# A change to a kernel

A Trainium2 kernel in raw Bass for eight cores. Each change is traced through the code before it is run; then its result is given, and at the end why.

## The reference

~~~python
import jax, jax.numpy as jnp
from jax import lax
import numpy as np
D_MODEL = 1024
BATCH = 8
SEQ = 2048
DEPTH = 1
DEC_BATCH = 16
DEC_SEQ = 64
PAST_LEN = 1024
CHUNK = 64
N_HEADS = 16
HEAD_DIM = 64
ATTN_DIM = N_HEADS * HEAD_DIM
CONV_DIM = 1024
CONV_WIDTH = 3
D_FF = 2816
Q_BLOCK = 128
N_MOD = 9
EPS = 1e-6
OFF_Q = 0
OFF_K = OFF_Q + ATTN_DIM
OFF_V = OFF_K + ATTN_DIM
OFF_F = OFF_V + ATTN_DIM
OFF_B = OFF_F + N_HEADS
OFF_C = OFF_B + CONV_DIM
OFF_X = OFF_C + CONV_DIM
OFF_GA = OFF_X + CONV_DIM
OFF_GC = OFF_GA + ATTN_DIM
IN_COLS = OFF_GC + CONV_DIM
MIX_DIM = ATTN_DIM
kernel_name = "fox_shortconv_macaron_adaln_stream"
def rmsnorm(x, g):
    xf = x.astype(jnp.float32)
    y = xf * lax.rsqrt(jnp.mean(xf * xf, axis=-1, keepdims=True) + EPS)
    return (y * g.astype(jnp.float32)).astype(x.dtype)
def modulate(h, shift, scale):
    return h * (1 + scale[:, None, :]) + shift[:, None, :]
def swiglu(h, w_in, w_out):
    a, b = jnp.split(h @ w_in, 2, axis=-1)
    return (jax.nn.silu(a) * b) @ w_out
def fox_attention(q, k, v, logf, past_k, past_v, past_logf):
    B, H, T, _ = q.shape
    P = past_k.shape[2]
    k_all = jnp.concatenate([past_k.astype(k.dtype), k], axis=2)
    v_all = jnp.concatenate([past_v.astype(v.dtype), v], axis=2)
    F = jnp.cumsum(jnp.concatenate([past_logf.astype(jnp.float32), logf], axis=-1), axis=-1)
    k_pos = jnp.arange(P + T)
    q_pos = P + jnp.arange(T)
    Fq = F[..., P:]
    scale = HEAD_DIM ** -0.5
    def attend(args):
        qb, Fqb, qpb = args
        s = jnp.einsum('bhqd,bhkd->bhqk', qb, k_all, preferred_element_type=jnp.float32) * scale
        s = s + (Fqb[..., :, None] - F[..., None, :])
        s = jnp.where(k_pos[None, :] <= qpb[:, None], s, -jnp.inf)
        p = jax.nn.softmax(s, axis=-1)
        return jnp.einsum('bhqk,bhkd->bhqd', p.astype(v_all.dtype), v_all)
    if T <= Q_BLOCK:
        return attend((q, Fq, q_pos))
    nb = T // Q_BLOCK
    qb = q.reshape(B, H, nb, Q_BLOCK, HEAD_DIM).transpose(2, 0, 1, 3, 4)
    Fqb = Fq.reshape(B, H, nb, Q_BLOCK).transpose(2, 0, 1, 3)
    qpb = q_pos.reshape(nb, Q_BLOCK)
    o = lax.map(attend, (qb, Fqb, qpb))
    return o.transpose(1, 2, 0, 3, 4).reshape(B, H, T, HEAD_DIM)
def short_conv(u, past_u, w):
    T = u.shape[1]
    up = jnp.concatenate([past_u.astype(u.dtype), u], axis=1)
    y = w[0] * up[:, 0:T]
    for j in range(1, CONV_WIDTH):
        y = y + w[j] * up[:, j:j + T]
    return y, up[:, -(CONV_WIDTH - 1):]
def encoder_layer(x, c, past_k, past_v, past_logf, past_u,
                  w_ada, b_ada, g_ffn1, w_ffn1_in, w_ffn1_out, g_mix, w_in, b_f,
                  conv_w, w_out, g_ffn2, w_ffn2_in, w_ffn2_out):
    B, T, _ = x.shape
    mod = jax.nn.silu(c) @ w_ada + b_ada
    sh1, sc1, gt1, sh2, sc2, gt2, sh3, sc3, gt3 = jnp.split(mod, N_MOD, axis=-1)
    h = modulate(rmsnorm(x, g_ffn1), sh1, sc1)
    x = x + 0.5 * gt1[:, None, :] * swiglu(h, w_ffn1_in, w_ffn1_out)
    h = modulate(rmsnorm(x, g_mix), sh2, sc2)
    z = h @ w_in
    def heads(a):
        return a.reshape(B, T, N_HEADS, HEAD_DIM).transpose(0, 2, 1, 3)
    q = heads(z[..., OFF_Q:OFF_K])
    k = heads(z[..., OFF_K:OFF_V])
    v = heads(z[..., OFF_V:OFF_F])
    logf = jax.nn.log_sigmoid((z[..., OFF_F:OFF_B] + b_f).astype(jnp.float32)).transpose(0, 2, 1)
    o_attn = fox_attention(q, k, v, logf, past_k, past_v, past_logf)
    o_attn = o_attn.transpose(0, 2, 1, 3).reshape(B, T, ATTN_DIM)
    u = z[..., OFF_C:OFF_X] * z[..., OFF_X:OFF_GA]
    conv_y, new_u = short_conv(u, past_u, conv_w)
    o_conv = z[..., OFF_B:OFF_C] * conv_y
    m = (jax.nn.sigmoid(z[..., OFF_GA:OFF_GC]) * o_attn
         + jax.nn.sigmoid(z[..., OFF_GC:IN_COLS]) * o_conv)
    x = x + gt2[:, None, :] * (m @ w_out)
    h = modulate(rmsnorm(x, g_ffn2), sh3, sc3)
    x = x + 0.5 * gt3[:, None, :] * swiglu(h, w_ffn2_in, w_ffn2_out)
    return x, k, v, logf, new_u
def setup_inputs(seed: int = 0) -> dict:
    key = jax.random.key(seed)
    ks = jax.random.split(key, 24)
    f32 = jnp.float32
    nrm = lambda k, s, sc: jax.random.normal(k, s, f32) * sc
    gain = lambda k, s: 1.0 + 0.05 * jax.random.normal(k, s, f32)
    return {
        "x_prompt": nrm(ks[0], (BATCH, SEQ, D_MODEL), 1.0),
        "x_sample": nrm(ks[1], (DEC_BATCH, DEC_SEQ, D_MODEL), 1.0),
        "cache_k": nrm(ks[2], (DEPTH, DEC_BATCH, N_HEADS, PAST_LEN, HEAD_DIM), 1.0),
        "cache_v": nrm(ks[3], (DEPTH, DEC_BATCH, N_HEADS, PAST_LEN, HEAD_DIM), 1.0),
        "cache_logf": jax.nn.log_sigmoid(2.5 + jax.random.normal(ks[4], (DEPTH, DEC_BATCH, N_HEADS, PAST_LEN), f32)),
        "state_conv": nrm(ks[5], (DEPTH, DEC_BATCH, CONV_WIDTH - 1, CONV_DIM), 1.0),
        "c_prompt": nrm(ks[6], (BATCH, D_MODEL), 1.0),
        "c_sample": nrm(ks[7], (DEC_BATCH, D_MODEL), 1.0),
        "w_ada": nrm(ks[8], (DEPTH, D_MODEL, N_MOD * D_MODEL), D_MODEL ** -0.5),
        "b_ada": nrm(ks[9], (DEPTH, N_MOD * D_MODEL), 0.02),
        "g_ffn1": gain(ks[10], (DEPTH, D_MODEL)),
        "w_ffn1_in": nrm(ks[11], (DEPTH, D_MODEL, 2 * D_FF), D_MODEL ** -0.5),
        "w_ffn1_out": nrm(ks[12], (DEPTH, D_FF, D_MODEL), D_FF ** -0.5),
        "g_mix": gain(ks[13], (DEPTH, D_MODEL)),
        "w_in": nrm(ks[14], (DEPTH, D_MODEL, IN_COLS), D_MODEL ** -0.5),
        "b_f": jax.random.uniform(ks[15], (DEPTH, N_HEADS), f32, 1.0, 4.0),
        "conv_w": nrm(ks[16], (DEPTH, CONV_WIDTH, CONV_DIM), CONV_WIDTH ** -0.5),
        "w_out": nrm(ks[17], (DEPTH, MIX_DIM, D_MODEL), MIX_DIM ** -0.5),
        "g_ffn2": gain(ks[18], (DEPTH, D_MODEL)),
        "w_ffn2_in": nrm(ks[19], (DEPTH, D_MODEL, 2 * D_FF), D_MODEL ** -0.5),
        "w_ffn2_out": nrm(ks[20], (DEPTH, D_FF, D_MODEL), D_FF ** -0.5),
        "g_final": gain(ks[21], (D_MODEL,)),
    }
def reference(x_prompt, x_sample, cache_k, cache_v, cache_logf, state_conv, c_prompt, c_sample,
              w_ada, b_ada, g_ffn1, w_ffn1_in, w_ffn1_out, g_mix, w_in, b_f, conv_w, w_out,
              g_ffn2, w_ffn2_in, w_ffn2_out, g_final):
    Bp = x_prompt.shape[0]
    empty_kv = jnp.zeros((Bp, N_HEADS, 0, HEAD_DIM), x_prompt.dtype)
    empty_f = jnp.zeros((Bp, N_HEADS, 0), jnp.float32)
    zero_u = jnp.zeros((Bp, CONV_WIDTH - 1, CONV_DIM), x_prompt.dtype)
    xp, xs = x_prompt, x_sample
    kp, vp, fp, up, ksm, vsm, fsm, usm = [], [], [], [], [], [], [], []
    for l in range(DEPTH):
        w = (w_ada[l], b_ada[l], g_ffn1[l], w_ffn1_in[l], w_ffn1_out[l], g_mix[l], w_in[l], b_f[l],
             conv_w[l], w_out[l], g_ffn2[l], w_ffn2_in[l], w_ffn2_out[l])
        xp, k_, v_, f_, u_ = encoder_layer(xp, c_prompt, empty_kv, empty_kv, empty_f, zero_u, *w)
        kp.append(k_); vp.append(v_); fp.append(f_); up.append(u_)
        xs, k_, v_, f_, u_ = encoder_layer(xs, c_sample, cache_k[l], cache_v[l], cache_logf[l],
                                           state_conv[l], *w)
        ksm.append(k_); vsm.append(v_); fsm.append(f_); usm.append(u_)
    y_prompt = rmsnorm(xp, g_final)
    y_sample = rmsnorm(xs, g_final)
    return (y_prompt, y_sample,
            jnp.stack(kp), jnp.stack(vp), jnp.stack(fp), jnp.stack(up),
            jnp.stack(ksm), jnp.stack(vsm), jnp.stack(fsm), jnp.stack(usm))
~~~

## The kernel

This version passes the check below. Parts that the changes do not touch are left out, as marked.

~~~python
import struct
import numpy as np
import concourse.bass as bass
import concourse.mybir as mybir
from concourse.bass_utils import run_bass_kernel_spmd
from contextlib import ExitStack
F32 = mybir.dt.float32
BF16 = mybir.dt.bfloat16
AF = mybir.ActivationFunctionType
ALU = mybir.AluOpType
NCORES = 8
D = 1024
NT = 2176
NPR = 2048
# ... lines 15 to 29 left out
MASKVAL = -30000.0
NSLOT = 8
def bfpair(v):
    hi = struct.unpack("<I", struct.pack("<f", v))[0] >> 16
    return struct.unpack("<f", struct.pack("<I", hi << 16 | hi))[0]
# ... lines 35 to 45 left out
    def mark(self, key):
        self.count += self.step
        self.value[key] = self.count
        return self.h, self.step
# ... lines 50 to 56 left out
    def wait_ge(self, sig, key):
        if self.dry:
            return
        v = sig.at(key)
        if self.met.get(sig.name, 0) < v:
            self.met[sig.name] = v
            self.e.wait_ge(sig.h, v)
# ... lines 64 to 73 left out
        self.add = add
# ... lines 75 to 94 left out
def make_plan():
    plan = []
    def add(k, **kw):
        kw["k"] = k
        plan.append(kw)
# ... lines 100 to 168 left out
        bank = nbank[tb] = stat_bank()
# ... lines 170 to 185 left out
    def pop_mods(m):
        for _ in range(m):
            if modq:
                modq.pop(0)()
# ... lines 190 to 201 left out
    def out_phase(ph, nk, norm=None, p=None, after_x=None, order=ALL):
# ... lines 203 to 208 left out
        for tb in order:
            for mo in range(8):
                bank = cnt["out"] % 4
                cnt["out"] += 1
                add("out", ph=ph, tb=tb, mo=mo, bank=bank, free=list(emptied[bank]))
# ... lines 214 to 254 left out
    def ada_slice(q):
        bank = (4, 5, 6, 4)[q]
        add("ada_slice", q=q, bank=bank, free=list(emptied[bank]))
        emptied[bank] = [("dve", ("ada_slice", q))]
    def first_mm(q):
        for k in (2 * q, 2 * q + 1):
            add("first", i=k)
# ... lines 262 to 277 left out
    many = lambda what, lo, hi: [(what, k) for k in range(lo, hi)]
# ... lines 279 to 303 left out
    def ada_kind(kind):
        bank = stat_bank()
        add("ada", kind=kind, bank=bank, free=list(emptied[bank]))
# ... lines 307 to 322 left out
    rot = {"s": 0, "o": 0, "p": 0, "pt": 0, "stg": 0, "stx": 0, "ob": 0}
# ... lines 324 to 330 left out
    def later(n, fn):
        due.append((gs[0] + n, fn))
    def tick():
        gs[0] += 1
        i = 0
        while i < len(due):
            if due[i][0] <= gs[0]:
                due.pop(i)[1]()
            else:
                i += 1
    def flush():
        while due:
# ... lines 343 to 355 left out
    def proj_units(w, c, g, half, tb, evict, mark=None, last=False):
        box = {}
        cost = 4 * TBS[tb][1] / 512.0
        def u1():
            box["b"] = nxt_of("p", p_banks)
            add("proj", w=w, c=c, g=g, half=half, tb=tb, part=0, bank=box["b"], free=list(emptied[box["b"]]))
        def u2():
            add("proj", w=w, c=c, g=g, half=half, tb=tb, part=1, bank=box["b"], free=[])
            if last:
                ring.done(("in", c, g), ("proj", w, c, tb))
            held.add(box["b"])
            later(1, lambda: (evict(box["b"]), held.discard(box["b"])))
# ... lines 368 to 376 left out
    def v_units(c, tg, last=False):
        tiles = list(range(tg * 4, min(17, tg * 4 + 4)))
        box = {}
        def evict():
            b = box["b"]
# ... lines 382 to 384 left out
        def fin():
            if last:
                ring.done(("in", c, 0), ("vp", c, tg))
            held.add(box["b"])
            later(1, lambda: (evict(), held.discard(box["b"])))
        def u1():
            box["b"] = nxt_of("p", p_banks)
            add("vproj", c=c, tg=tg, tiles=tiles[0:2], bank=box["b"], free=list(emptied[box["b"]]),
                end=len(tiles) <= 2)
            if len(tiles) <= 2:
                fin()
        def u2():
            add("vproj", c=c, tg=tg, tiles=tiles[2:], bank=box["b"], free=[], end=True)
# ... lines 398 to 417 left out
    def conv_units(c):
        units = []
        for tb in range(5):
# ... lines 421 to 430 left out
            def ev_g(b, tb=tb):
                add("cg_out", c=c, tb=tb, bank=b, first=(c, tb) not in attn_done,
# ... lines 433 to 437 left out
            units += proj_units("x", c, 2, 1, tb, ev_x, last=lst)
            units += proj_units("b", c, 3, 1, tb, ev_b)
            units += proj_units("g", c, 3, 0, tb, ev_g, last=lst)
        return units
    def kv_units(c):
        units = []
        for tb in range(5):
            units += k_units(c, tb)
# ... lines 446 to 451 stand in the diff
    def new_step(c):
        n = step_no["n"]
        step_no["n"] += 1
        last_step[c] = n
        return n
    ob_after = {}
    def ob_next():
        x_ = rot["ob"] % 2
        rot["ob"] += 1
        return x_
    def exp_of(n, st, **kw):
        t = st["pt"] = rot["pt"] % 4
        rot["pt"] += 1
        add("exp", n=n, pt=t, bank=st["b"], after=pt_after.get(t), **kw)
        emptied[st["b"]] = [("act", ("exp", n))]
    def prompt_steps(c, qb, hh, obx):
        nt_ = 4 * qb + 4
        steps = []
        box = {}
        for i in range(nt_):
            lo = max(i - 4 * qb, 0) * 128
            st = {}
            def S(i=i, lo=lo, st=st):
                n = st["n"] = new_step(c)
# ... lines 476 to 489 stand in the diff
                        obx["x"] = ob_next()
                    x_ = obx["x"]
                    add("fin", c=c, qb=qb, hh=hh, n=st["n"], bank=box["o"], ob=x_, after=ob_after.get(x_))
                    emptied[box["o"]] = [("dve", ("fin", c, qb, hh))]
                    if hh == 1:
                        later(3, lambda: transpose_out(c, qb, x_, 4))
            steps.append(((512 - lo) / 512.0 + 0.25, S, E, V))
        return steps
    def sample_steps(c, s, obx):
        steps = []
        box = {}
        for part in range(3):
            st = {}
            def S(part=part, st=st):
                n = st["n"] = new_step(c)
                st["b"] = nxt_of("s", S_BANKS)
                add("SS", n=n, c=c, s=s, part=part, bank=st["b"], free=list(emptied[st["b"]]))
                last_sample[c] = n
            def E(part=part, st=st):
                exp_of(st["n"], st, lo=0, hi=512 if part < 2 else 128)
            def V(part=part, st=st):
                if part == 0:
                    box["o"] = nxt_of("o", O_BANKS)
                    box["free"] = list(emptied[box["o"]])
                add("SV", n=st["n"], c=c, s=s, part=part, pt=st["pt"], bank=box["o"],
                    free=box["free"] if part == 0 else [])
                pt_after[st["pt"]] = ("V", st["n"])
                if part == 2:
                    if s == 0:
                        obx["x"] = ob_next()
                    x_ = obx["x"]
                    add("sfin", c=c, s=s, n=st["n"], bank=box["o"], ob=x_, after=ob_after.get(x_))
                    emptied[box["o"]] = [("dve", ("sfin", c, s))]
                    if s == 1:
                        later(5, lambda: transpose_out(c, 4, x_, 1))
            steps.append((1.0 if part < 2 else 0.4, S, E, V))
        return steps
    def transpose_out(c, tb, x_, nt_):
        b = nxt_of("p", p_banks)
        add("tr", c=c, tb=tb, ob=x_, nt=nt_, bank=b, free=list(emptied[b]))
        ob_after[x_] = ("tr", c, tb)
        held.add(b)
        later(1, lambda: (gate_out(c, tb, b), held.discard(b)))
    def gate_out(c, tb, b):
        while ("ga", c, tb) not in marks:
            side_one()
        assert (c, tb) in ga_evicted, (c, tb)
        add("gate_out", c=c, tb=tb, bank=b, first=(c, tb) not in conv_done)
# ... lines 538 to 540 left out
    def side_one():
        cost, fn = side_q.pop(0)
# ... lines 543 to 559 left out
    def f_block(tb):
        bank = nxt_of("p", p_banks)
        add("f", tb=tb, bank=bank, free=list(emptied[bank]))
# ... lines 563 to 610 left out
    for c in range(8):
        xb = {}
        for qb in range(4):
            obx = {}
            for hh in range(2):
                all_steps += [(c,) + s_ for s_ in prompt_steps(c, qb, hh, obx)]
            if qb == 0:
                for s in range(2):
                    all_steps += [(c,) + s_ for s_ in sample_steps(c, s, xb)]
                all_steps.append((c, 0.0, None, None, lambda c=c: (cache_loads(c + 1) if c < 7 else None)))
# ... lines 621 to 642 left out
    for n in range(-LA, N):
        if n >= 0:
            c = all_steps[n][0]
            if c != ncur:
                while side_q:
# ... lines 648 to 657 left out
        if m_ < N:
            c2, w2, S_, E_, V_ = all_steps[m_]
            if m_ > 0 and all_steps[m_ - 1][0] != c2:
                while side_q:
                    tick()
                    side_one()
                tick()
            if S_ is not None:
                S_()
                E_()
        if n < 0:
            continue
        c, w, S_, E_, V_ = all_steps[n]
        done_w += w
# ... lines 672 to 680 stand in the diff
    flush()
    add("conv_state")
    for tb in (2, 3, 4):
        add("x_back", tb=tb, after=last_step[7])
    ring.done("kc", ("V", last_sample[7]))
    out_phase(2, 8, norm=lambda tb, i: n_mod(2, tb, i), p=2, order=MID)
    for q in range(4):
        ring.done(("wout", q), ("out", 2, 3, 7))
# ... lines 689 to 710 left out
def build_program():
# ... lines 712 to 743 left out
    with ExitStack() as ctx:
# ... lines 745 to 748 left out
        RG = sb("RG", [128, 11 * NT], BF16)
# ... lines 750 to 757 left out
        ident_bf = sb("ident_bf", [128, 128], BF16)
        maskneg = sb("maskneg", [128, 128], BF16)
# ... lines 760 to 773 left out
        PB = [ctx.enter_context(nc.psum_tensor("pb%d" % i, [128, 512], F32)) for i in range(8)]
# ... lines 775 to 793 left out
        CH = 16384
        q_aug = [rxb(0, 2 * NT).rearrange("p (h t) -> p h t", h=2),
                 rxb(2 * CH, 2 * NT).rearrange("p (h t) -> p h t", h=2)]
        v_ext = [rxb(8704, 17 * 132).rearrange("p (i h d) -> p i h d", i=17, h=2),
                 rxb(2 * CH + 8704, 17 * 132).rearrange("p (i h d) -> p i h d", i=17, h=2)]
        k_aug = [rxb(CH, 2 * NT).rearrange("p (h t) -> p h t", h=2),
# ... lines 800 to 813 left out
        PT = [RG[:, 8 * NT + i * 512:8 * NT + (i + 1) * 512] for i in range(4)]
# ... lines 815 to 866 left out
        pe_done = sem("pe_done")
        act_done = sem("act_done")
        dve_done = sem("dve_done")
        pool_done = sem("pool_done")
# ... lines 871 to 891 left out
        signals = [pe_done, act_done, dve_done, pool_done, c_in, const_in, wf_in, fcd_out, lf_out, row_first, row_rest,
                   kc_in, vst_in, y_out, cv_out, *slot_in, *ada_in, *x_in, *lfc_in, *x_spilled, *fd_out,
                   *row_in, *kcrow_in, *stg_out.values()]
        def tensor_program(pe):
            mm = pe.e.matmul
            def bank_free(t):
                for who, key in t["free"]:
# ... lines 899 to 903 left out
            for t in plan:
                k = t["k"]
                if k == "stat":
                    p, tb, b = t["p"], t["tb"], t["bank"]
                    n = TBS[tb][1]
                    pe.wait_ge(pool_done, "ones")
                    bank_free(t)
                    if t["summed"]:
                        pe.wait_ge(pool_done, ("add", p, tb, 7))
                        ins = mm(PB[b][:, 0:n], lhsT=ones_bf[:], rhs=SQS[tb % 2][:, 0:n], start=True, stop=True)
                    else:
# ... lines 915 to 919 left out
                        for i in range(8):
                            ins = mm(PB[b][:, 0:n], lhsT=ones_bf[:], rhs=SQB[i][:, 0:n], start=i == 0, stop=i == 7)
                    ins.then_inc(*pe_done.mark(("stat", p, tb)))
                elif k == "ada_slice":
# ... lines 924 to 927 left out
                    for i_, kind in enumerate((1, 0)):
                        v = ada_early(kind, q).rearrange("p (j k n) -> p j k n", j=2, k=8)
                        for j2 in range(2):
                            o = i_ * 6 + j2 * 3
                            for i in range(8):
                                ins = mm(PB[b][:, o:o + 3], lhsT=v[:, j2, i, :], rhs=CSB[:, i * 3:i * 3 + 3],
                                         start=i == 0, stop=i == 7)
                    ins.then_inc(*pe_done.mark(("ada_slice", q)))
                elif k == "ada":
                    kind, b = t["kind"], t["bank"]
                    bank_free(t)
                    for q in range(4):
# ... lines 940 to 942 left out
                        for j2 in range(2):
                            jj = 2 * q + j2
                            for i in range(8):
                                ins = mm(PB[b][:, jj * 3:jj * 3 + 3], lhsT=v[:, j2, i, :],
                                         rhs=CSB[:, i * 3:i * 3 + 3], start=i == 0, stop=i == 7)
                    ins.then_inc(*pe_done.mark(("ada", kind)))
                elif k == "first":
# ... lines 950 to 953 left out
                    for j in range(2):
                        v = wtile(("w1i", j))
                        for a in range(2):
                            ins = mm(PB[2 * a + j][:, 0:512], lhsT=v[:, a, i, :], rhs=H[:, i, 0:512],
                                     start=i == 0, stop=i == 7)
                    ins.then_inc(*pe_done.mark(("first", i)))
                elif k == "ffn":
# ... lines 961 to 965 left out
                    for a, b, free in ((0, n_ % 2, t["free_a"]), (1, 2 + n_ % 2, t["free_b"])):
                        for who, key in free:
                            pe.wait_ge(done[who], key)
                        for i in range(8):
                            ins = mm(PB[b][:, 0:n], lhsT=v[:, a, i, :], rhs=H[:, i, t0:t0 + n],
                                     start=i == 0, stop=i == 7)
                        ins.then_inc(*pe_done.mark(("ffab"[0:2] + "ab"[a], n_)))
                elif k == "out":
# ... lines 974 to 985 left out
                    for q in range(nk):
                        o = (q % 2) * 1024 + mo * 128
                        ins = mm(PB[b][:, 0:n], lhsT=WS[slot_of[tiles[q // 2]]][:, o:o + 128],
                                 rhs=src[:, q, t0:t0 + n], start=q == 0, stop=q == nk - 1)
                    ins.then_inc(*pe_done.mark(("out", ph, tb, mo)))
                elif k == "proj":
# ... lines 992 to 997 left out
                    for i in range(4 * t["part"], 4 * t["part"] + 4):
                        ins = mm(PB[b][:, 0:n], lhsT=v[:, t["half"], i, :], rhs=H[:, i, t0:t0 + n],
# ... lines 1000 to 1002 left out
                elif k == "vproj":
# ... lines 1004 to 1008 left out
                    for ti in t["tiles"]:
                        qi = ti - tg * 4
                        for i in range(8):
                            ins = mm(PB[b][:, qi * 128:(qi + 1) * 128], lhsT=H[:, i, ti * 128:(ti + 1) * 128],
                                     rhs=v[:, 1, i, :], start=i == 0, stop=i == 7)
                    if t["end"]:
                        ins.then_inc(*pe_done.mark(("vp", c, tg)))
                elif k == "f":
# ... lines 1017 to 1021 left out
                    for i in range(8):
                        ins = mm(PB[b][0:16, 0:n], lhsT=wfv[:, i, :], rhs=H[:, i, t0:t0 + n],
                                 start=i == 0, stop=i == 7)
                    ins.then_inc(*pe_done.mark(("f", tb)))
                elif k == "S":
                    c, qb, hh, i, lo, b = t["c"], t["qb"], t["hh"], t["i"], t["lo"], t["bank"]
                    st = c % 2
                    q0 = qb * 512
                    pe.wait_ge(dve_done, ("k", c, i // 4))
                    if c == 0:
                        pe.wait_ge(act_done, ("q", c, qb))
                        pe.wait_ge(row_first, "k")
                        if qb > 0:
                            pe.wait_ge(row_rest, "k")
                    else:
                        pe.wait_ge(dve_done, ("q", c, qb))
# ... lines 1038 to 1058 stand in the diff
                    qc = NPR + SQ * s
                    if c == 0:
                        pe.wait_ge(act_done, ("q", c, 4))
                        pe.wait_ge(row_rest, "k")
                    else:
                        pe.wait_ge(dve_done, ("q", c, 4))
                        pe.wait_ge(row_in[c % 2], ("k", c))
                    bank_free(t)
                    if part < 2:
                        pe.wait_ge(kc_in, c)
                        pe.wait_ge(kcrow_in[s], c)
                        for i in range(4):
                            for hh in range(2):
                                o = (i * 2 + hh) * 64
                                ins = mm(PB[b][:, o:o + 64],
                                         lhsT=kc_aug[0:68, s, hh, (part * 4 + i) * 128:(part * 4 + i + 1) * 128],
                                         rhs=qa[0:68, hh, qc:qc + SQ], start=True, stop=True)
                    else:
                        pe.wait_ge(dve_done, ("k", c, 4))
                        for hh in range(2):
                            mm(PB[b][:, hh * 64:(hh + 1) * 64], lhsT=ka[0:68, hh, NPR:NPR + 128],
                               rhs=qa[0:68, hh, qc:qc + SQ], start=hh == 0, stop=False, skip_group_check=True)
                        ins = mm(PB[b][:, 0:128], lhsT=ident_bf[:], rhs=mask2[:, s * 128:(s + 1) * 128],
                                 start=False, stop=True, skip_group_check=True)
                    ins.then_inc(*pe_done.mark(("S", t["n"])))
                elif k == "SV":
                    c, s, part, b = t["c"], t["s"], t["part"], t["bank"]
                    bank_free(t)
                    if part < 2:
                        pe.wait_ge(dve_done, ("vc", c))
                        pe.wait_ge(act_done, ("exp", t["n"]))
                        for i in range(4):
                            ins = mm(PB[b][:, 0:132], lhsT=PT[t["pt"]][:, i * 128:(i + 1) * 128],
                                     rhs=vc_ext[:, s, part * 4 + i, :, :].rearrange("p h d -> p (h d)"),
                                     start=part == 0 and i == 0, stop=False)
                    else:
                        pe.wait_ge(dve_done, ("v", c, 4))
                        pe.wait_ge(act_done, ("exp", t["n"]))
                        ins = mm(PB[b][:, 0:132], lhsT=PT[t["pt"]][:, 0:128],
                                 rhs=v_ext[c % 2][:, 16, :, :].rearrange("p h d -> p (h d)"), start=False, stop=True)
                    ins.then_inc(*pe_done.mark(("V", t["n"])))
                elif k == "tr":
# ... lines 1101 to 1104 left out
                    for j in range(t["nt"]):
                        ins = pe.e.transpose(pv[:, j * 128:(j + 1) * 128], OB[t["ob"]][:, j, :], ident_bf[:])
                    ins.then_inc(*pe_done.mark(("tr", c, tb)))
        def scalar_program(act):
            actv = act.e.activation
            for t in plan:
# ... lines 1111 to 1114 left out
                elif k == "sq":
# ... lines 1116 to 1125 left out
                    if t["sqf"] is not None:
                        act.wait_ge(pool_done, t["sqf"])
                    actv(out=SQB[i][:, 0:n], in_=xt(i, tb), func=AF.Square).then_inc(*act_done.mark(("sq", p, tb, i)))
                elif k == "sum":
# ... lines 1130 to 1132 left out
                    if t["after"] is not None:
                        act.wait_ge(pool_done, t["after"])
# ... lines 1135 to 1145 left out
                elif k == "mod":
# ... lines 1147 to 1149 left out
                    for (lo, ln_, seq_) in segs(tb):
                        ins = actv(out=H[:, i, t0 + lo:t0 + lo + ln_], in_=TW[t["t"]][:, lo:lo + ln_], func=AF.Identity,
                                   bias=mod_ap(SH_OF[p], i, seq_), scale=1.0)
                    ins.then_inc(*act_done.mark(("mod", p, tb, i)))
                elif k == "first_out":
                    act.wait_ge(pe_done, ("first", 7))
# ... lines 1156 to 1177 left out
                elif k == "q_out":
# ... lines 1179 to 1184 left out
                    for hh in range(2):
                        ins = actv(out=q_aug[c % 2][0:64, hh, t0:t0 + n], in_=PB[b][hh * 64:(hh + 1) * 64, 0:n],
# ... lines 1187 to 1228 left out
                elif k == "exp":
                    lo, hi = t["lo"], t["hi"]
# ... lines 1231 to 1233 left out
                    actv(out=PT[t["pt"]][:, lo:hi], in_=PB[t["bank"]][:, lo:hi], func=AF.Exp).then_inc(
                        *act_done.mark(("exp", t["n"])))
        def vector_program(dve):
            v = dve.e
            def own(key):
                dve.wait_ge(dve_done, key)
            for t in plan:
# ... lines 1241 to 1264 left out
                elif k == "ada":
# ... lines 1266 to 1268 left out
                    ins = v.tensor_tensor(out=MOD[:, sl24], in0=PB[b][:, 0:24], in1=BADA[:, sl24], op=ALU.add)
                    if kind in ADA_OF:
# ... lines 1271 to 1273 left out
                        ins = v.scalar_tensor_tensor(
# ... lines 1275 to 1283 left out
                elif k == "mod":
                    p, tb, i, b = t["p"], t["tb"], t["i"], t["bank"]
                    x_ = xt(i, tb)
# ... lines 1287 to 1294 left out
                    for (lo, ln_, seq_) in segs(tb):
                        ins = v.scalar_tensor_tensor(
                            out=TW[t["t"]][:, lo:lo + ln_], in0=x_[:, lo:lo + ln_], scalar=der_ap(A_OF[p], i, seq_),
                            in1=PB[b][:, lo:lo + ln_], op0=ALU.mult, op1=ALU.mult)
# ... lines 1299 to 1318 left out
                elif k == "csum":
# ... lines 1320 to 1324 left out
                    if s == 1:
                        dve.wait_ge(pool_done, ("csplit", 0, hf))
# ... lines 1327 to 1332 left out
                elif k == "resid":
                    ph, tb, mo, b = t["ph"], t["tb"], t["mo"], t["bank"]
                    x_ = xt(mo, tb)
# ... lines 1336 to 1345 left out
                    for (lo, ln_, seq_) in segs(tb):
                        ins = v.scalar_tensor_tensor(
# ... lines 1348 to 1351 left out
                elif k == "final":
                    tb, i, b = t["tb"], t["i"], t["bank"]
                    n = TBS[tb][1]
                    x_ = xt(i, tb)
# ... lines 1356 to 1360 left out
                elif k == "k_out":
# ... lines 1362 to 1370 left out
                    for hh in range(2):
                        ins = v.tensor_copy(out=k_aug[c % 2][0:64, hh, t0:t0 + n],
                                            in_=PB[b][hh * 64:(hh + 1) * 64, 0:n])
                    ins.then_inc(*dve_done.mark(("k", c, tb)))
                elif k == "v_out":
# ... lines 1376 to 1379 left out
                    v.tensor_copy(
                        out=v_ext[c % 2][:, tb * 4:tb * 4 + nt_, :, 0:64],
                        in_=PB[b][:, 0:nt_ * 128].rearrange("p (i h d) -> p i h d", i=nt_, h=2)).then_inc(
                        *dve_done.mark(("v", c, tb)))
                elif k == "q_out":
# ... lines 1385 to 1389 left out
                    if c == 1:
                        dve.wait_ge(pool_done, ("f_split", 4))
                    for hh in range(2):
                        ins = v.tensor_scalar(
                            out=q_aug[c % 2][0:64, hh, t0:t0 + n], in0=PB[b][hh * 64:(hh + 1) * 64, 0:n],
                            scalar1=0.125, scalar2=None, op0=ALU.mult)
                    ins.then_inc(*dve_done.mark(("q", c, tb)))
                elif k == "cx_out":
                    c, tb, b = t["c"], t["tb"], t["bank"]
                    t0, n = TBS[tb]
                    if tb == 0:
                        dve.wait_ge(const_in, "conv")
                        if c == 0:
                            dve.wait_ge(pool_done, ("f_split", 4))
                            dve.wait_ge(pool_done, "u_pad")
# ... lines 1405 to 1433 left out
                elif k == "cb_out":
# ... lines 1435 to 1438 left out
                    if tb < 4:
                        ins = v.tensor_tensor(out=T_M[:, 0:n], in0=PB[b][:, 0:n], in1=T_CY[:, 0:n], op=ALU.mult)
                    else:
                        ins = v.tensor_tensor(
# ... lines 1443 to 1446 left out
                elif k == "cg_out":
# ... lines 1448 to 1455 left out
                    if t["first"]:
# ... lines 1457 to 1467 left out
                elif k == "gate_out":
# ... lines 1469 to 1477 left out
                    if t["first"]:
# ... lines 1479 to 1489 left out
                elif k == "fin":
                    c, qb, hh, b = t["c"], t["qb"], t["hh"], t["bank"]
                    ov = PB[b][:, 0:264].rearrange("p (j d) -> p j d", j=4)
                    rr = (qb + hh) % 2
                    rc = REC[:, rr * 4:rr * 4 + 4]
                    dve.wait_ge(pe_done, ("V", t["n"]))
                    v.reciprocal(out=rc, in_=ov[:, :, 64]).then_inc(*dve_done.mark(("rec", c, qb, hh)))
                    if hh == 0:
                        dve.wait_ge(x_spilled[2], 0)
                        dve.wait_ge(pool_done, ("f_split", 4))
                        if t["after"] is not None:
                            dve.wait_ge(pe_done, t["after"])
                    own(("rec", c, qb, hh))
                    v.tensor_tensor(out=OB[t["ob"]][:, :, hh * 64:(hh + 1) * 64], in0=ov[:, :, 0:64],
                                    in1=rc.unsqueeze(2).to_broadcast([128, 4, 64]), op=ALU.mult).then_inc(
                        *dve_done.mark(("fin", c, qb, hh)))
                elif k == "sfin":
                    c, s, b = t["c"], t["s"], t["bank"]
                    rc = REC[:, s * 4:s * 4 + 2]
                    dve.wait_ge(pe_done, ("V", t["n"]))
# ... lines 1510 to 1551 left out
                elif k == "vc_out":
                    c = t["c"]
                    dve.wait_ge(vst_in, c)
                    dve.wait_ge(pool_done, "vc_rows")
                    if t["after"] is not None:
                        dve.wait_ge(pe_done, ("V", t["after"]))
                    v.tensor_copy(out=vc_ext[:, :, :, :, 0:64], in_=VST).then_inc(*dve_done.mark(("vc", c)))
        def gpsimd_program(pool):
            g = pool.e
            last = [None]
            def own():
                if last[0] is not None:
                    pool.wait_ge(pool_done, last[0])
            def end(ins, key):
                ins.then_inc(*pool_done.mark(key))
                last[0] = key
            def split(src, rest, parts, n, key):
                own()
                end(g.tensor_copy(out=parts[:, 0, 0:n], in_=src), (*key, 0))
                own()
                end(g.tensor_tensor(out=rest[:, 0:n], in0=src, in1=parts[:, 0, 0:n], op=ALU.subtract), (*key, 1))
                own()
                end(g.tensor_copy(out=parts[:, 1, 0:n], in_=rest[:, 0:n]), (*key, 2))
                own()
                end(g.tensor_tensor(out=parts[:, 2, 0:n], in0=rest[:, 0:n], in1=parts[:, 1, 0:n],
                                    op=ALU.subtract), key)
            for t in plan:
# ... lines 1579 to 1593 left out
                elif k == "consts":
                    end(g.memset(ones_bf[:], 1.0), "ones")
                    own()
                    end(g.memset(zer_bf[:], 0.0), "zer")
                    own()
                    end(g.affine_select(out=ident_bf[:], in_=zer_bf[:], pattern=[[-1, 128]], compare_op=ALU.not_equal,
                                        fill=1.0, base=0, channel_multiplier=1), "ident")
                    own()
                    end(g.affine_select(out=maskneg[:], in_=zer_bf[:], pattern=[[1, 128]], compare_op=ALU.is_ge,
                                        fill=MASKVAL, base=0, channel_multiplier=-1), "maskneg")
                    for hh in range(2):
# ... lines 1605 to 1607 left out
                        end(g.tensor_copy(out=m0, in_=maskneg[:, 0:64]), ("mask2", 0, hh))
                        own()
                        end(g.affine_select(out=m1, in_=zer_bf[:, 0:64], pattern=[[1, 64]], compare_op=ALU.is_ge,
                                            fill=MASKVAL, base=64, channel_multiplier=-1), ("mask2", 1, hh))
                        own()
                        end(g.affine_select(out=m1, in_=m1, pattern=[[0, 64]], compare_op=ALU.is_ge, fill=MASKVAL,
                                            base=-64, channel_multiplier=1), ("mask2", 2, hh))
                    g.dma_start(out=WF[:], in_=w_f).then_inc(*wf_in.mark(0))
                    pool.wait_ge(x_in[1], 0)
                elif k == "sum":
# ... lines 1618 to 1626 left out
                    end(g.tensor_tensor(out=o[:, 0:n], in0=SQF[0][:, 0:n], in1=SQF[t["s"]][:, 0:n], op=ALU.add),
# ... lines 1628 to 1634 left out
                elif k == "const_rows":
                    st = t["st"]
                    if st == 0:
                        pool.wait_ge(x_spilled[0], 0)
                        pool.wait_ge(x_spilled[1], 0)
                        pool.wait_ge(act_done, ("mod", 1, 1, 7))
                    else:
                        for i in (2, 3):
                            pool.wait_ge(x_spilled[i], 0)
                        for i in range(4):
                            pool.wait_ge(stg_out[("x", i)], (("ks", 0, 2), ("vs", 0, 2), ("ks", 0, 3), ("vs", 0, 3))[i])
                        pool.wait_ge(act_done, ("mod", 1, 3, 7))
                        pool.wait_ge(dve_done, ("flf", 4))
                    own()
                    end(g.memset(q_aug[st][64:68, :, :].bitcast(F32), bfpair(1.0)), ("q_one", st))
                    own()
                    end(g.memset(k_aug[st][64:68, :, :].bitcast(F32), bfpair(-1.0)), ("k_one", st))
                    own()
                    end(g.memset(v_ext[st][:, :, :, 64:66].bitcast(F32), bfpair(2.0)), ("v_one", st))
                elif k == "kc_rows":
                    pool.wait_ge(pe_done, ("out", 1, 3, 7))
                    own()
                    end(g.memset(kc_aug[64:68, :, :, :].bitcast(F32), bfpair(-1.0)), "kc_one")
                    own()
                    end(g.memset(U[:, 0:2], 0.0), "u_pad")
                elif k == "vc_rows":
                    own()
                    pool.wait_ge(act_done, ("sqf", 1, 3, 7))
                    end(g.memset(vc_ext[:, :, :, :, 64:66].bitcast(F32), bfpair(2.0)), "vc_rows")
                elif k == "cache_in":
                    c = t["c"]
                    if t["after"] is not None:
                        pool.wait_ge(pe_done, ("V", t["after"]))
                        pool.wait_ge(dve_done, ("vc", c - 1))
                    own()
# ... lines 1670 to 1675 stand in the diff
                    if tb == 0:
                        pool.wait_ge(x_spilled[2], 0)
                        pool.wait_ge(act_done, ("mod", 1, 2, 7))
                    pool.wait_ge(dve_done, ("ff", tb))
                    split(FFA[:, t0:t0 + n], FR, FHA[:, :, t0:t0 + n], n, ("f_split", tb))
                    own()
                    g.dma_start(out=fd[:, :, t0:t0 + n].rearrange("r h t -> h r t"),
                                in_=FHA[:, :, t0:t0 + n]).then_inc(*fd_out[tb > 0].mark(tb))
                elif k == "row_in" and t["c"] == 0:
                    lo, hi = (0, 512) if t["part"] == 0 else (512, NT)
# ... lines 1686 to 1692 left out
                    g.dma_start(out=q_aug[0][64:65, :, lo:hi], in_=fd[0:1, 0:2, lo:hi]).then_inc(*sig.mark("q"))
                    g.dma_start(out=k_aug[0][65:68, :, lo:hi], in_=fd[:, 0:2, lo:hi]).then_inc(*sig.mark("k"))
        def sync_program(sp):
            s_ = sp.e
            for t in plan:
# ... lines 1698 to 1723 left out
                elif k == "csum":
                    s, hf = t["s"], t["hf"]
                    sp.wait_ge(pool_done, ("csplit", s, hf))
# ... lines 1727 to 1745 left out
                elif k == "cache_in":
                    c = t["c"]
                    sp.wait_ge(fcd_out, (1, 1))
                    sp.wait_ge(pool_done, "kc_one")
                    if t["after"] is not None:
                        sp.wait_ge(pe_done, ("V", t["after"]))
# ... lines 1752 to 1754 left out
                elif k == "row_in" and t["c"] > 0:
# ... lines 1756 to 1759 left out
                    sp.wait_ge(pool_done, ("v_one", 1))
                    if t["after"] is not None:
                        sp.wait_ge(pe_done, ("V", t["after"]))
                    s_.dma_start(out=q_aug[st][64:65, :, :], in_=fd[0:1, 2 * c:2 * c + 2, :]).then_inc(
                        *row_in[st].mark(("q", c)))
                    s_.dma_start(out=k_aug[st][65:68, :, :], in_=fd[:, 2 * c:2 * c + 2, :]).then_inc(
                        *row_in[st].mark(("k", c)))
                elif k == "x_back":
                    tb = t["tb"]
                    sp.wait_ge(x_spilled[tb], 0)
                    sp.wait_ge(pe_done, ("V", t["after"]))
# ... lines 1771 to 1818 left out
def _prep(x_prompt, x_sample, cache_k, cache_v, cache_logf, state_conv, c_prompt, c_sample,
# ... lines 1820 to 1838 left out
    for c in range(8):
        for g in groups:
            t = np.stack([wk[:, :, o + c * 128:o + (c + 1) * 128] for o in g], axis=0)
            parts.append(t.transpose(2, 0, 1, 3).reshape(128, 2048))
# ... lines 1843 to 1853 left out
    for c in range(NCORES):
# ... lines 1855 to 1867 left out
        in_maps.append(m)
    return in_maps
def _assemble(R):
    y_prompt = np.empty((8, NPR, D), np.float32)
    y_sample = np.empty((16, SQ, D), np.float32)
    k_prompt = np.empty((1, 8, 16, NPR, 64), np.float32)
    v_prompt = np.empty((1, 8, 16, NPR, 64), np.float32)
    logf_prompt = np.empty((1, 8, 16, NPR), np.float32)
# ... lines 1876 to 1880 left out
    for c in range(NCORES):
# ... lines 1882 to 1889 left out
        y_prompt[c] = y[:NPR]
        k_prompt[0, c] = kk[:, :NPR]
        v_prompt[0, c] = vv[:, :NPR]
        logf_prompt[0, c] = lf[:, :NPR]
        conv_prompt[0, c] = cv[0]
        for s in range(2):
            sl = slice(NPR + SQ * s, NPR + SQ * (s + 1))
# ... lines 1897 to 1910 left out
~~~

## The check

Each version is built for the chip and then run in the instruction-level simulator with its race detector on. The run must end, and the outputs must be finite and agree with the reference within bounds. A version can fail by a data race, a semaphore race, a deadlock, NaN or inf, wrong values, a read of memory that it has not written, or a refusal by the build. The simulator fills memory that was never written with NaN and refuses most reads of bytes that still belong to an earlier tile.

## Change 1, to the kernel above

~~~diff
--- before.py
+++ after.py
@@ -446,6 +446,7 @@
             units += v_units(c, tb, last=(tb == 4))
         return units
     pt_after = {}
+    held_back = []
     step_no = {"n": 0}
     last_step = {}
     last_sample = {}
@@ -476,14 +477,27 @@
                 st["b"] = nxt_of("s", S_BANKS)
                 add("S", n=n, c=c, qb=qb, hh=hh, i=i, lo=lo, diag=i >= 4 * qb, bank=st["b"],
                     free=list(emptied[st["b"]]))
-            def E(lo=lo, st=st):
+            def E(i=i, lo=lo, st=st):
                 exp_of(st["n"], st, lo=lo, hi=512)
+                if i >= 4 * qb:
+                    add("mask", n=st["n"], pt=st["pt"], lo=lo)
             def V(i=i, lo=lo, st=st):
                 if i == 0:
                     box["o"] = nxt_of("o", O_BANKS)
                     box["free"] = list(emptied[box["o"]])
-                add("V", n=st["n"], c=c, qb=qb, hh=hh, i=i, lo=lo, pt=st["pt"], bank=box["o"],
-                    free=box["free"] if i == 0 else [])
+                jd = lo // 128
+                if i < 4 * qb:
+                    add("V", n=st["n"], c=c, qb=qb, hh=hh, i=i, js=range(4), pt=st["pt"], bank=box["o"],
+                        first=i == 0, masked=False, end=True, free=box["free"] if i == 0 else [])
+                    pt_after[st["pt"]] = ("V", st["n"])
+                    return
+                if jd < 3:
+                    add("V", n=st["n"], c=c, qb=qb, hh=hh, i=i, js=range(jd + 1, 4), pt=st["pt"], bank=box["o"],
+                        first=i == 0, masked=False, end=False, free=box["free"] if i == 0 else [])
+                held_back.append(lambda: V_masked(i, jd, st))
+            def V_masked(i, jd, st):
+                add("V", n=st["n"], c=c, qb=qb, hh=hh, i=i, js=[jd], pt=st["pt"], bank=box["o"],
+                    first=False, masked=True, end=True, free=[])
                 pt_after[st["pt"]] = ("V", st["n"])
                 if i == nt_ - 1:
                     if hh == 0:
@@ -672,9 +686,13 @@
         target = csum[c] * min(1.0, done_w / (wsum[c] * 0.97))
         while side_q and done_c + side_q[0][0] * 0.5 <= target:
             done_c += side_one()
+        while held_back:
+            held_back.pop(0)()
         V_()
         if c < 7 and (n == 6 or (n > 8 and all_steps[n - 6][0] != c and all_steps[n - 5][0] == c)):
             row_loads(c + 1)
+    while held_back:
+        held_back.pop(0)()
     while side_q:
         tick()
         side_one()
@@ -1038,21 +1056,23 @@
                         pe.wait_ge(row_in[st], ("k", c))
                     bank_free(t)
                     ins = mm(PB[b][:, lo:512], lhsT=k_aug[st][0:68, hh, i * 128:(i + 1) * 128],
-                             rhs=q_aug[st][0:68, hh, q0 + lo:q0 + 512], start=True, stop=not t["diag"])
-                    if t["diag"]:
-                        ins = mm(PB[b][:, lo:lo + 128], lhsT=ident_bf[:], rhs=maskneg[:], start=False, stop=True)
+                             rhs=q_aug[st][0:68, hh, q0 + lo:q0 + 512], start=True, stop=True)
                     ins.then_inc(*pe_done.mark(("S", t["n"])))
                 elif k == "V":
-                    c, qb, hh, i, lo, b = t["c"], t["qb"], t["hh"], t["i"], t["lo"], t["bank"]
+                    c, qb, hh, i, b = t["c"], t["qb"], t["hh"], t["i"], t["bank"]
                     pe.wait_ge(dve_done, ("v", c, i // 4))
                     bank_free(t)
-                    pe.wait_ge(act_done, ("exp", t["n"]))
+                    if t["masked"]:
+                        pe.wait_ge(pool_done, ("mask", t["n"]))
+                    else:
+                        pe.wait_ge(act_done, ("exp", t["n"]))
                     ov = PB[b][:, 0:264].rearrange("p (j d) -> p j d", j=4)
-                    for j in range(lo // 128, 4):
+                    for j in t["js"]:
                         ins = mm(ov[:, j, 0:65], lhsT=PT[t["pt"]][:, j * 128:(j + 1) * 128],
-                                 rhs=v_ext[c % 2][:, i, hh, 0:65], start=i == 0 and j == 0, stop=i == 4 * qb + j,
-                                 skip_group_check=True)
-                    ins.then_inc(*pe_done.mark(("V", t["n"])))
+                                 rhs=v_ext[c % 2][:, i, hh, 0:65], start=t["first"] and j == t["js"][0],
+                                 stop=i == 4 * qb + j, skip_group_check=True)
+                    if t["end"]:
+                        ins.then_inc(*pe_done.mark(("V", t["n"])))
                 elif k == "SS":
                     c, s, part, b = t["c"], t["s"], t["part"], t["bank"]
                     qa, ka = q_aug[c % 2], k_aug[c % 2]
@@ -1670,6 +1690,11 @@
                     g.dma_start(out=kc_aug[0:64, :, :, :].rearrange("p s h t -> p (s h t)"),
                                 in_=kcT[c * 64:(c + 1) * 64, :]).then_inc(*kc_in.mark(c))
                     g.dma_start(out=SCR[:, 0:2048], in_=vc[c * 128:(c + 1) * 128, :]).then_inc(*vst_in.mark(c))
+                elif k == "mask":
+                    pt = PT[t["pt"]][:, t["lo"]:t["lo"] + 128]
+                    pool.wait_ge(act_done, ("exp", t["n"]))
+                    end(g.affine_select(out=pt, in_=pt, pattern=[[1, 128]], compare_op=ALU.is_ge, fill=0.0, base=0,
+                                        channel_multiplier=-1), ("mask", t["n"]))
                 elif k == "f_sum":
                     tb = t["tb"]
                     t0, n = TBS[tb]
~~~

### Trace

1. Hunks in order.
 - `held_back = []`: a planner list of deferred closures.
 - `E`: adds a plan item `mask` after `exp` when `i >= 4 * qb`; touches `PT`, `pool_done`.
 - `V`: full tiles keep four products; a diagonal tile splits into columns `jd+1..3` and a deferred `V_masked` for `jd`; touches the O bank, `pt_after`, `fin`, `ob_after`.
 - Main loop: `held_back` drains before each `V_()`, and once after the loop.
 - PE `S`: the `ident_bf` x `maskneg` matmul goes; `stop=True`.
 - PE `V`: waits `("mask", n)` on `pool_done` or `("exp", n)` on `act_done`; start moves to the first `j` of `js`; the increment comes only with `end`.
 - Pool: `affine_select` in place on `PT[pt][:, lo:lo+128]`, fill 0.0.

2. Closures. `held_back.append(lambda: V_masked(i, jd, st))` captures locals of one `V` call. `V_masked` is rebound on each loop trip, but beside its parameters its body takes from `prompt_steps` only `box`, `obx`, `c`, `qb`, `hh`, `nt_`, which are constant per call of `prompt_steps`. The late binding is harmless.

3. Mask polarity. The partition is the key, the free index the query. The condition is `0 - p + x >= 0`, so entries with query at or after key stay and the rest become 0. This is the pattern that built `maskneg`. `PT` is SBUF (`RG`), so Pool may touch it, and the bf16 in-place form already occurs for `mask2`.

4. Accumulation, `qb=0`. `i=0`, `jd=0`: `js=range(1,4)`, `first=True`, start at `j=1`. The Trainium skill (PSUM) states that `first_mm` clears the bits of the whole 2 KiB bank over the written quadrants, so columns of `j=0` have clear bits. The deferred `j=0` product with start false then overwrites. `i=1`: `js=2,3` add, then masked `j=1` adds to the tile-0 product. `i=3`: `jd=3`, no first part, only masked `j=3`. For `qb=3`, `i=0` starts at `j=0` as before, and tile 15 supplies only `j=3`. Each `(i, j)` pair with `j >= jd` occurs once. The sums are complete, the bank order sound.

5. Disjoint columns. Does the undeferred part read while Pool writes? At `i=1`, `qb=0`, Pool writes columns 128..255 and PE reads 256..511. At `jd=3` there is no undeferred part. The deferred product waits `("mask", n)`, and the mask waits `("exp", n)`. That chain covers the bytes.

6. Semaphore on Pool. `mask` has no `own()`; could its increment pass an earlier one? Each Q7 core takes instructions in order, and an instruction completes once all eight have done their share, so completion counts rise in order. Successive masks touch different `PT` slots unless the slot was recycled through `V`. The keys `("mask", n)` differ from `("mask2", ...)`. No ambiguous wait shows.

7. Cycles. Pool sits in plan order; `cache_in` waits `("V", after)` of a sample step, which is not deferred. At a chunk change, side work is issued before the drain, so an eviction waiting on the last `V` of the previous chunk could precede that `V` in the plan. PE would have to need that eviction before it reached the deferred product, and evictions come one tick later through `later(1, ...)`. The waits of `v_out` are left out. No printed line makes a cycle.

8. Output banks. `fin` is now planned at the next iteration, before that iteration's `V_()` takes `box["free"]`. So `emptied[box["o"]]` is set before the next O bank is claimed. For the last step the drain after the loop does the same, ahead of `flush()` and `x_back`. `fin` waits `("V", n)`, marked only by the `end` part, which is last on the in-order PE. This closes.

9. `PT` recycling. `exp_of` takes slot `rot["pt"] % 4` and waits `pt_after.get(t)`, which must name the step four uses earlier. At iteration `n` the look-ahead plans step `n + LA` first, while the deferred `V` of step `n-1` enters the plan later in that iteration. With `LA = 2`, step `n+2` reuses the slot of `n-2`, already planned. With `LA = 3` it reuses the slot of `n-1`; on a diagonal step `pt_after` would still name `n-5`, and the exp would be unordered with the deferred read and the mask. The line that sets `LA` is left out, so this stays possible, not shown.

10. What `exp` now receives. Before, masked scores had -30000 added before the exponential, giving 0. Now `AF.Exp` runs on the raw diagonal tile and writes bf16 to `PT`. How large can a masked score be? The term is `Fq - Fk`, which for key after query equals the sum of `-logf` over the positions between, always positive, up to 127 of them. No row maximum is subtracted; the printed `exp` has only `func=AF.Exp`.

11. Size of that sum. `logf = log_sigmoid(z + b_f)`, `b_f` uniform in 1..4. The modulation has standard deviation near 0.6 (`silu(c)` has mean square about 0.36), so `z` has about 1.3 in all; about 0.6 of it, from the shift, is constant over a sequence for one head. A head with `b_f` near 1.2 and a shift of -0.6 has centre 0.6; with token spread near 1.2, mean `-logf` is about 0.6. Over 127 positions that is 76, with a spread near 7 per tile, and 16 diagonal tiles per head raise the largest to near 88. The scaled dot product adds a few units. With centre 0.3 the mean is about 0.7, giving 89 before any spread.

12. How many heads. The chance that `b_f` plus the shift falls below about 0.6 is near 3 per cent, and there are 8 x 16 prompt heads, so about four are expected. float32 and bf16 exponentials overflow near 88.7. An infinity in `PT` above the diagonal is therefore likely in at least one head, though not certain for the fixed seed.

13. Does the infinity reach an output? `affine_select` replaces those entries with 0 and the deferred product reads only after that, so a true selection gives finite outputs. The undeferred columns never hold masked entries. But the infinity is on the way: the exponential makes it, and a check of intermediate values likely meets it before the selection. The ScalarE page of the Trainium skill describes clamping and special results per function but gives no finite saturation for `Exp`.

14. Sample steps keep `mask2` before the exponential, so only prompt diagonals are exposed. Other scores keep the decaying sign of `Fq - Fk`.

15. Weighing. The masking, bank bits, closures and Pool ordering hold. Two dangers remain: overflow of the unmasked exponential, which follows from printed lines and input statistics, and a `PT` reuse race that depends on the unprinted `LA`. The first rests on more evidence. The forecast is an infinity written by `exp` into a prompt diagonal tile; a pass would need the sums to stay below 88 or the check to disregard an intermediate infinity, together with `LA` of at most 2.

Verdict before the run: it produces NaN or inf (chance of passing: 30 in 100).

### Result

The version produced NaN or inf.

~~~text
NonfiniteError: dt.float32@pb0_set:[[512, 128], [1, 512]]_acted has 6 nonfinite elements, 0.0091552734375%
~~~

## Why change 1 failed

Another version passed the same check. Against the failing version:

~~~diff
--- before.py
+++ after.py
@@ -1055,8 +1055,14 @@
                         pe.wait_ge(dve_done, ("q", c, qb))
                         pe.wait_ge(row_in[st], ("k", c))
                     bank_free(t)
-                    ins = mm(PB[b][:, lo:512], lhsT=k_aug[st][0:68, hh, i * 128:(i + 1) * 128],
-                             rhs=q_aug[st][0:68, hh, q0 + lo:q0 + 512], start=True, stop=True)
+                    if t["diag"]:
+                        ins = mm(PB[b][:, lo:lo + 128], lhsT=k_aug[st][0:69, hh, i * 128:(i + 1) * 128],
+                                 rhs=q_aug[st][0:69, hh, q0 + lo:q0 + lo + 128], start=True, stop=True)
+                        lo += 128
+                    if lo < 512:
+                        ins = mm(PB[b][:, lo:512], lhsT=k_aug[st][0:68, hh, i * 128:(i + 1) * 128],
+                                 rhs=q_aug[st][0:68, hh, q0 + lo:q0 + 512], start=True, stop=True,
+                                 skip_group_check=t["diag"])
                     ins.then_inc(*pe_done.mark(("S", t["n"])))
                 elif k == "V":
                     c, qb, hh, i, b = t["c"], t["qb"], t["hh"], t["i"], t["bank"]
@@ -1665,6 +1671,14 @@
                             pool.wait_ge(stg_out[("x", i)], (("ks", 0, 2), ("vs", 0, 2), ("ks", 0, 3), ("vs", 0, 3))[i])
                         pool.wait_ge(act_done, ("mod", 1, 3, 7))
                         pool.wait_ge(dve_done, ("flf", 4))
+                    halves = lambda a: a[64:69, :, 0:NPR].rearrange("p h (i x t) -> p h i x t", x=2, t=64)
+                    for x_ in range(2):
+                        own()
+                        end(g.memset(halves(q_aug[st])[:, :, :, x_, :].bitcast(F32),
+                                     bfpair((MASKVAL, 0.0)[x_])), ("q_half", st, x_))
+                        own()
+                        end(g.memset(halves(k_aug[st])[:, :, :, x_, :].bitcast(F32),
+                                     bfpair((0.0, 1.0)[x_])), ("k_half", st, x_))
                     own()
                     end(g.memset(q_aug[st][64:68, :, :].bitcast(F32), bfpair(1.0)), ("q_one", st))
                     own()
~~~

The message counts 6 non-finite elements in a `[128, 512]` result built from `pb0`, and 6/65536 is 0.0091552734375%. So an activation over a whole bank overflowed; since the repair above lowers only diagonal prompt scores, it was `func=AF.Exp` on a diagonal prompt tile with `lo` 0, though neither key nor step is named.

The removed `ident_bf`/`maskneg` matmul added `MASKVAL` before the exponential. Without it, a key after its query keeps, up to the rounding of `Fq`, `Fq - Fk`, a positive sum of up to 127 `-logf` terms. No row maximum is subtracted, and above about 88.7 the exponential is infinite. Deciding rule: the checker rejects a non-finite result of an activation at that activation (`_acted` in the message), even where `affine_select` would later overwrite it.

The repair adds row 68: `MASKVAL` for the first 64 queries times 1.0 for the last 64 keys of each 128. The `0:69` matmul lowers that block before the exponential. Remaining masked pairs lie at most 63 apart, about half the sum. This prevents the overflow for these inputs, without excluding it for much lower gates.

On a chip, Pool would replace the infinity with `fill=0.0` before the product waiting on `("mask", n)` reads it, so likely only the checker objects (not run).

The trace in hindsight. The forecast was right, by the right cause. Steps 10 to 13 decided it: an unmasked `AF.Exp` over a positive decay sum, with the infinity caught before the selection. Step 11 is false in "a spread near 7 per tile": at centre 0.6 and token spread near 1.2, one `-logf` has deviation near 0.5, so 127 give about 5.6, and "near 88" becomes about 86. Step 10 leaves out that `fd[0:1, ...]` gives the query row only the leading part of `Fq`, so each query's scores are also shifted by the remainder of that rounding, and "always positive" holds only up to it. Step 11's centre of 0.3 and step 12's 3 per cent and four heads recount correctly. Steps 7 and 9 rested on left-out lines. The passing version keeps the same deferral and slot rotation, so the `PT` race of step 9 did not arise in its simulated run.

To carry over. When a causal mask moves from before an exponential to after it, bound the masked scores first: with a decay bias and no subtracted maximum they grow with distance and can overflow before the mask discards them.
